# A change to a kernel

A Trainium2 kernel in raw Bass. Each change is traced through the code before it is run; then its result is given, and at the end why.

## The inputs

From the reference program:

~~~python
D_MODEL = 1024
BATCH = 1
SEQ = 512
DEPTH = 1
EPS = 1e-6
D_MIX = D_MODEL
GLA_HEADS = 4
GLA_DK = 64
GLA_DV = 128
GLA_WIDTH = GLA_HEADS * GLA_DV
GLA_QK_WIDTH = GLA_HEADS * GLA_DK
GLA_GATE_RANK = 16
GLA_GATE_NORMALIZER = 16.0
GLA_CHUNK = 64
SSD_HEADS = 8
SSD_HEAD_DIM = 64
SSD_WIDTH = SSD_HEADS * SSD_HEAD_DIM
SSD_GROUPS = 2
SSD_STATE = 64
SSD_CONV = 4
SSD_CHUNK = 128
SSD_BC_WIDTH = SSD_GROUPS * SSD_STATE
SSD_CONV_DIM = SSD_WIDTH + 2 * SSD_BC_WIDTH
IN_SIZES = (GLA_QK_WIDTH, GLA_QK_WIDTH, GLA_WIDTH, GLA_GATE_RANK, GLA_WIDTH,
            SSD_WIDTH, SSD_CONV_DIM, SSD_HEADS)
IN_TOTAL = (2 * GLA_QK_WIDTH + 2 * GLA_WIDTH + GLA_GATE_RANK
            + SSD_WIDTH + SSD_CONV_DIM + SSD_HEADS)
PEER_HEADS = 8
PEER_KEYS = 128
PEER_EXPERTS = PEER_KEYS * PEER_KEYS
PEER_TOPK = 16
PEER_DQ = 256
PEER_HALF = PEER_DQ // 2
PEER_BLOCK = 128
DEPTH_2 = 2
CHUNK = 64
N_A_LAYERS = DEPTH_2 // 2
N_B_LAYERS = DEPTH_2 - N_A_LAYERS
GMLP_BLOCK = 128
LN_EPS = 1e-5
def setup_inputs(seed=0):
    out = dict(first_inputs(seed))
    for name, value in second_inputs(seed + 1).items():
        if name != "x":
            out[name + "_2"] = value
    return out
def setup_inputs(seed=0):
    import zlib
    import numpy as np
    out = dict(_drawn_inputs(seed))
    spreads = {}
    factors = {'gla_norm_w': 3.313,
     'a_ln_b_2': 6.16,
     'ssd_conv_b': 3.333,
     'ssd_norm_w': 4.134,
     'norm_ffn_w': 3.382}
    for name, (base, spread) in spreads.items():
        noise = np.random.default_rng([zlib.crc32(name.encode()), seed]).standard_normal(out[name].shape)
        drawn = base * np.exp(spread * noise) if base else spread * noise
        out[name] = jnp.asarray(drawn.astype(out[name].dtype))
    for name, factor in factors.items():
        out[name] = (out[name] * factor).astype(out[name].dtype)
    return out
~~~

## The kernel

This version passes the check below. Parts that the changes do not touch are left out, as marked.

~~~python
import numpy as np
import concourse.bass as bass
from concourse import mybir
from contextlib import ExitStack
F32 = mybir.dt.float32
# ... lines 6 to 17 stand in the diff
COLS = {}
_n = 0
for _name, _k in (("mix", 8), ("ffn", 8), ("fin", 8), ("g2", 64), ("kv", 8), ("glab", 2), ("glan", 1),
                  ("cw", 24), ("cb", 6), ("dskip", 4), ("ssdn", 4), ("dtb", 1), ("alog", 1)):
    COLS[_name] = _n
    _n += _k
NVEC = _n
IN_A, IN_V, IN_R, IN_Z, W_OUT, W_Q, W_U, W_V = 0, 5, 9, 21, 23, 31, 47, 175
A_V, A_U, A_O, F0, W_K, W_V2, W_Q2, W_O2, F1, NT = 303, 311, 319, 327, 391, 399, 407, 415, 423, 487
# ... lines 27 to 34 left out
        self.sq, self.add, self.pe, self.act, self.dve, self.rs = sq, add, pe, act, dve, rs
def sum_counts():
    out, sq, add, pe, act, dve, rs = {}, 0, 0, 0, 0, 0, 0
    for name, n, how in SUMS:
        fixed = name in ("in", "av", "up0", "k", "up1")
        out[name] = Counts(sq, add, pe, act, dve, 2 if fixed else rs % 2)
        sq, add, rs = sq + n, add + n - 1, rs + (not fixed)
        pe, act, dve = pe + {"b": 1, "bt": 2, "s": 2}[how], act + {"b": 1, "bt": 2, "s": 2}[how], dve + {"b": 1, "bt": 2, "s": 2}[how]
    return out
def build_program(nc, A, out):
    ctx = ExitStack()
    def sb(name, shape, dt=F32, scope=None):
        return (scope or ctx).enter_context(nc.sbuf_tensor(name, shape, dt))
    def sem(name):
# ... lines 49 to 67 stand in the diff
    vec = sb("vec", [128, NVEC])
    warmb = sb("warmb", [128, 1])
    epsc = sb("epsc", [128, 1])
    leps = sb("leps", [128, 1])
    ps = [ctx.enter_context(nc.psum_tensor(f"ps{i}", [128, T], F32)) for i in range(8)]
    RS, RS4 = rsb[:, 2, :], rst4[:, 2, :]
    mixer = ExitStack()
# ... lines 75 to 106 left out
    Ss = sb("Ss", [128, 4, 256], scope=ssd)
    scm = sb("scm", [128, 2, T], scope=ssd)
    LT = sb("LT", [128, 4, T], scope=ssd)
    ce = sb("ce", [128, 2, T], scope=ssd)
# ... lines 111 to 121 stand in the diff
    sS = sb("sS", [128, 3, T], scope=top)
# ... lines 123 to 153 stand in the diff
    uT = sb("uTs", [128, 8, T], scope=ga)
    vn = sb("vn", [128, 4, 1024], scope=ga)
    mo = sb("mo", [128, 8, T], scope=ga)
# ... lines 157 to 160 left out
    ga.close()
    ff = ExitStack()
# ... lines 163 to 165 left out
    ff.close()
    at = ExitStack()
    kTs = sb("kTs", [128, 8, T], scope=at)
    qTs = sb("qTs", [128, 8, T], scope=at)
    vs = sb("vs", [128, 4, 1024], scope=at)
    bias = sb("bias", [128, 2, T], scope=at)
    sc_ = sb("sc_", [128, 3, 1280], scope=at)
    pt = sb("pt", [128, 2, 1280], scope=at)
# ... lines 174 to 180 stand in the diff
    s_vec = sem("s_vec")
    s_x = [sem(f"s_x{i}") for i in range(4)]
    s_const = sem("s_const")
    s_wd = [sem(f"s_wd{i}") for i in range(4)]
    s_wh, s_wl, s_wuse = sem("s_wh"), sem("s_wl"), sem("s_wuse")
    s_xt, s_xh, s_xlp, s_xld = sem("s_xt"), sem("s_xh"), sem("s_xlp"), sem("s_xld")
    s_sq, s_add, s_sum, s_root, s_rec = sem("s_sq"), sem("s_add"), sem("s_sum"), sem("s_root"), sem("s_rec")
    XL, XH, p_n, d_n, h_n = {}, {}, 0, 0, 0
    for name, engines in XS.items():
        XL[name], XH[name] = [], []
        for e in engines:
            p_n, d_n, h_n = p_n + (e == "P"), d_n + (e == "D"), h_n + 1
            XL[name].append((s_xlp, p_n) if e == "P" else (s_xld, d_n))
# ... lines 194 to 200 stand in the diff
        if n >= NT:
            return
        if n >= 4:
            sp.wait_ge(s_wl, n - 3)
        sp.dma_start(wraw[:, n % 4, :], tiles[n]).then_inc(s_wd[n % 4], 16)
    def split_hi(act, n):
        if n >= NT:
            return
        act.wait_ge(s_wd[n % 4], 16 * (n // 4 + 1))
        if n >= 4:
            act.wait_ge(s_wuse, n - 3)
        act.activation(wh[:, n % 4, :], wraw[:, n % 4, :], ACT.Copy).then_inc(s_wh, 1)
# ... lines 213 to 218 stand in the diff
    freed = {}
    def bank_free(pe, b):
        if b in freed:
            pe.wait_ge(*freed[b])
# ... lines 223 to 245 left out
    def pe_linear(pe, tile0, ms, banks, x, done, xh=None, xl=None, kcs=8, t0=0, each=None, first=()):
# ... lines 247 to 249 left out
        while i < len(ms):
# ... lines 251 to 253 left out
            for q in range(per):
                for g in group:
                    pe.wait_ge(s_wl, tile0 + per * g + q + 1)
                for k in range(8):
                    kc = 8 * q + k
                    if i == 0 and x is not None:
                        pe.wait_ge(*x[kc])
                    for g in group:
                        s = (tile0 + per * g + q) % 4
                        cs = slice(k * 128, k * 128 + 128)
                        mm = three(pe, ps[banks[g]][:, t0:T], wh[:, s, cs], wl[:, s, cs], xh[:, kc, t0:T],
                                   xl[:, kc, t0:T], kc == 0, kc == kcs - 1)
                        if k == 7:
                            mm.then_inc(s_wuse, 1)
# ... lines 268 to 272 left out
    def pe_linear_tok(pe, tile0, half, banks, x, done):
        for b in banks:
            bank_free(pe, b)
        for q in range(4):
            n = tile0 + 4 * half + q
            s = n % 4
            pe.wait_ge(s_wl, n + 1)
            for k in range(2):
                kc = 2 * q + k
# ... lines 282 to 317 left out
        freed[b] = (s_root, N[name].act + 1)
# ... lines 319 to 333 left out
        freed[b] = (s_root, N[name].act + k + 1)
# ... lines 335 to 353 left out
        freed[b] = (s_root, a.act + 2)
# ... lines 355 to 367 left out
    def warm_sqrt(act):
        act.activation(warmb[:, :], epsc[:, :], ACT.Sqrt)
    XT = [(n, c) for n in ("in",) for c in range(8)] + [("out", c) for c in (4, 5, 6, 7)]
# ... lines 371 to 374 left out
    def x_tmp_free(e, name, c):
        k = XTK[name, c]
        if k >= 4:
            n0, c0 = XT[k - 4]
# ... lines 379 to 474 left out
        elif step in (4, 5):
# ... lines 476 to 493 left out
    def gla_make_pe(pe, h):
# ... lines 495 to 498 left out
        for c in range(4):
            cs = slice(c * 128, c * 128 + 128)
            mm = pe.matmul(ps[5][:, cs], kin[r:r + 64, m, cs], qT[r:r + 64, m, cs], start=True, stop=True)
        mm.then_inc(s_am, 1)
        freed[5] = (s_ac, 4 * h + 4)
# ... lines 504 to 519 left out
        freed[6] = (s_go, 2 * h + 1)
# ... lines 521 to 542 left out
    def gla_step_dve(dve, step):
        if step < 2:
            m = step
            g3 = Gc[:, m, :].rearrange("p (c i) -> p c i", i=64)
# ... lines 547 to 555 left out
        elif step in (4, 5):
# ... lines 557 to 583 left out
    def gla_make_dve(dve, h):
# ... lines 585 to 590 left out
        for c in range(4):
            cs = slice(c * 128, c * 128 + 128)
# ... lines 593 to 638 left out
        act.activation(z, z, ACT.Exp, scale=-1.0).then_inc(s_dta, 1)
# ... lines 640 to 669 left out
    def in_dve(dve):
# ... lines 671 to 700 left out
        for m in range(2):
# ... lines 702 to 705 left out
            for c in range(8):
                cs = slice(c * 64, c * 64 + 64)
# ... lines 708 to 758 left out
    def ssd_pe(pe):
# ... lines 760 to 766 left out
        freed[5] = (s_sd, 2)
# ... lines 768 to 796 left out
        for g in range(2):
# ... lines 798 to 800 left out
            for c in range(4):
                cs = slice(c * 128, c * 128 + 128)
# ... lines 803 to 805 left out
        for h in range(8):
# ... lines 807 to 818 left out
            for c in range(4):
                cs = slice(c * 128, c * 128 + 128)
# ... lines 821 to 944 left out
    def ssd_make_dve(dve, h):
# ... lines 946 to 948 left out
        for c in range(4):
            cs = slice(c * 128, c * 128 + 128)
# ... lines 951 to 1005 left out
    s_top = sem("s_top")
    def top_count(m, tc, k):
        return 5 * (4 * m + tc) + k
# ... lines 1009 to 1046 left out
        freed[b] = (s_ss, m + 1)
# ... lines 1048 to 1055 left out
    def score_act(act, m):
        act.wait_ge(s_qs, m + 1)
        if m >= 3:
            act.wait_ge(s_top, top_count(m - 3, 3, 5))
        act.activation(sS[:, m % 3, :], ps[score_bank(m)][:, :], ACT.Copy).then_inc(s_ss, 1)
    def query_act(act):
        split_hi(act, W_Q + 4)
        split_hi(act, W_Q + 5)
        for m in range(16):
            if m >= 2:
                split_hi(act, W_Q + m + 4)
            act.wait_ge(s_wuse, W_Q + m + 1)
            if m >= 2:
                act.wait_ge(s_qs, m - 1)
            act.activation(qb[:, m % 2, :], ps[B_Q[m]][:, :], ACT.Copy).then_inc(s_qe, 1)
# ... lines 1071 to 1073 left out
    def query_dve(dve):
        for m in range(16):
            dve.wait_ge(s_ss, m + 1)
            for tc in range(4):
                src, rr = sS[:, m % 3, tc * 128:(tc + 1) * 128], sR[:, tc, :]
                a8, b8 = tv[:, tc, m, 0:8], tv[:, tc, m, 8:16]
                dve.max(a8, src).then_inc(s_top, 1)
                dve.wait_ge(s_top, top_count(m, tc, 1))
                dve.max_index(ti[:, tc, m, 0:8], a8, src).then_inc(s_top, 1)
                dve.match_replace(rr, a8, src, NEG).then_inc(s_top, 1)
                dve.wait_ge(s_top, top_count(m, tc, 3))
                dve.max(b8, rr).then_inc(s_top, 1)
                dve.wait_ge(s_top, top_count(m, tc, 4))
                dve.max_index(ti[:, tc, m, 8:16], b8, rr).then_inc(s_top, 1)
    def query_pool(pool):
        for m in range(16):
            split_lo(pool, W_Q + m + 4)
    s_sec, s_secx = sem("s_sec"), sem("s_secx")
    s_itp, s_it = sem("s_itp"), sem("s_it")
# ... lines 1093 to 1128 stand in the diff
            dve.tensor_tensor(c3, tv[:, tc, 2 * h, :].unsqueeze(2).to_broadcast([128, 16, 16]),
                              tv[:, tc, 2 * h + 1, :].unsqueeze(1).to_broadcast([128, 16, 16]),
                              ALU.add).then_inc(s_sec, 1)
            dve.wait_ge(s_sec, n + 1)
            dve.max(a8, cf).then_inc(s_sec, 1)
            dve.wait_ge(s_sec, n + 2)
            dve.max_index(bp[:, tc, h, 0:8], a8, cf).then_inc(s_sec, 1)
            dve.match_replace(c2, a8, cf, NEG).then_inc(s_sec, 1)
            dve.wait_ge(s_sec, n + 4)
# ... lines 1138 to 1204 stand in the diff
                mm.then_inc(s_itp, 1)
# ... lines 1206 to 1212 stand in the diff
                    for c in range(4):
# ... lines 1214 to 1362 stand in the diff
        for m in range(125):
            n = W_V + m
            pe.wait_ge(s_wl, n + 1)
            pe.wait_ge(s_hl, m + 1)
            for dc in range(8):
                cs = slice(dc * 128, dc * 128 + 128)
                mm = three(pe, ps[dc][:, SP:T], wh[:, n % 4, cs], wl[:, n % 4, cs], Hh[:, m % 3, :], Hl[:, m % 3, :],
                           m == 0, False)
            mm.then_inc(s_wuse, 1)
        pe.wait_ge(s_wl, W_V + 128)
        pe.wait_ge(s_hl, 128)
        for dc in range(8):
            cs = slice(dc * 128, dc * 128 + 128)
            for m in range(125, 128):
                n = W_V + m
                mm = three(pe, ps[dc][:, SP:T], wh[:, n % 4, cs], wl[:, n % 4, cs], Hh[:, m % 3, :], Hl[:, m % 3, :],
                           False, m == 127)
# ... lines 1380 to 1444 stand in the diff
    def fin_act(act):
        root_act(act, "fin", 5, 1.0 / 1024)
        for c in range(8):
            act.wait_ge(s_fin, c + 1)
            fold_hi(act, "av", c, hT, "g2", 0)
        for c in range(8):
            sum_square(act, "av", c, hT[:, c, :])
# ... lines 1452 to 1468 left out
    def gmlp_sp(sp):
        sp.wait_ge(s_hp, 8)
        sp.dma_start(lngb[:, :, :], A["rows"]).then_inc(s_ld, 16)
        sp.dma_start(wsT[:, :, :], A["wsT"]).then_inc(s_ld, 16)
# ... lines 1473 to 1483 stand in the diff
            x_lo(pool, "ao", c, mo[:, c, :])
        for n in range(A_O + 4, A_O + 12):
            split_lo(pool, n)
    def gating_pe(pe, g):
# ... lines 1488 to 1491 left out
        bank_free(pe, b)
# ... lines 1493 to 1496 left out
        freed[b] = (s_gt, 2 * g + 1)
# ... lines 1498 to 1510 left out
    def gmlp_act(act):
# ... lines 1512 to 1516 left out
        for half in range(2):
# ... lines 1518 to 1521 left out
            act.wait_ge(s_wuse, A_V + 4 * half + 4)
            for tc in range(4):
                act.activation(vn[:, tc, half * 512:(half + 1) * 512], ps[B_TOK[half][tc]][:, :],
                               ACT.Gelu_apprx_tanh, scale=RS4[:, tc:tc + 1]).then_inc(s_vn, 1)
# ... lines 1526 to 1530 left out
        for m in range(8):
            split_hi(act, A_U + m + 4)
            act.wait_ge(s_ue, m + 1)
            act.activation(uT[:, m, :], tmpb[:, m % 4, :], ACT.Gelu_apprx_tanh).then_inc(s_ug, 1)
        act.wait_ge(s_wuse, A_O)
# ... lines 1536 to 1540 left out
        for m in range(8):
# ... lines 1542 to 1545 left out
            act.wait_ge(s_wuse, A_O + m + 1)
# ... lines 1547 to 1554 left out
        for half in range(2):
# ... lines 1556 to 1609 left out
        before = {"up0": "mo", "k": "f0", "up1": "o2"}[name]
# ... lines 1611 to 1623 left out
    def ffn_sp(sp, layer):
        t0 = (F0, F1)[layer]
        for n in range(t0 + 8, t0 + 72):
            load_w(sp, n)
    def ffn_pool(pool, layer):
        t0 = (F0, F1)[layer]
        for n in range(t0 + 4, t0 + 68):
            split_lo(pool, n)
    def ffn_pe(pe, layer):
        up, sq_ = "up0" if layer == 0 else "up1", "f0" if layer == 0 else "f1"
        for half in range(2):
            t0 = ffn_tile(layer, half, False, 0)
# ... lines 1636 to 1648 left out
    def ffn_act(act, layer):
        up, sq_ = "up0" if layer == 0 else "up1", "f0" if layer == 0 else "f1"
        for half in range(2):
            t0 = ffn_tile(layer, half, False, 0)
# ... lines 1653 to 1680 left out
    def ffn_dve(dve, layer):
# ... lines 1682 to 1685 left out
        for half in range(2):
            t0 = ffn_tile(layer, half, False, 0)
# ... lines 1688 to 1772 left out
    def att_scores_dve(dve, h):
# ... lines 1774 to 1778 left out
        for I, (b, o) in enumerate(sc_where(h)):
            n = 128 * (I + 1)
            dve.tensor_tensor_reduce(out=sc_[:, i, OFF[I]:OFF[I] + n], in0=ps[b][:, o:o + n],
                                     in1=bias[:, ib, 512 - n:512], scale=1.0, scalar=NEG, op0=ALU.add, op1=ALU.max,
                                     accum_out=mx[:, i, 0, I:I + 1]).then_inc(s_scr, 1)
# ... lines 1784 to 1814 left out
        freed[b] = (s_pa, 2 * h + 1)
# ... lines 1816 to 1819 left out
        freed[b] = (s_pd, 2 * h + 2)
# ... lines 1821 to 1825 left out
        freed[b] = (s_pa, 2 * h + 2)
# ... lines 1827 to 1836 left out
        freed[5] = (s_at, m + 1)
# ... lines 1838 to 1868 left out
        for half in range(2):
# ... lines 1870 to 1891 left out
        for half in range(2):
# ... lines 1893 to 2027 left out
    block = ctx.enter_context(nc.Block())
# ... lines 2029 to 2050 left out
    at = np.cumsum([0, 256, 256, 512, 16, 512, 512, 768, 8])
    q, k, vv, gl, go, z, xbc, dt = (w[:, at[i]:at[i + 1]] for i in range(8))
# ... lines 2053 to 2076 left out
    rows = np.stack([v["a_ln_g_2"][0], v["a_ln_b_2"][0], v["a_b_s_2"][0].reshape(1024)], 0)
    a["rows"] = np.ascontiguousarray(np.broadcast_to(rows[None], (128, 3, 1024)))
    idx = np.clip(384 + np.arange(128)[:, None] - np.arange(512)[None, :], -256, 256) + 256
# ... lines 2080 to 2103 left out
~~~

## The check

Each version is built for the chip and then run in the instruction-level simulator with its race detector on. The run must end, and the outputs must be finite and agree with the reference within bounds. A version can fail by a data race, a semaphore race, a deadlock, NaN or inf, wrong values, a read of memory that it has not written, or a refusal by the build. The simulator fills memory that was never written with NaN and refuses most reads of bytes that still belong to an earlier tile. The race detector takes semaphore waits and drains, with what follows from them, as order. Queue order serves between TensorE's matmuls and transposes, except in the row-tile case below; on another engine it does not order a compute instruction's write after an earlier compute instruction's read, whatever the distance. It also counts as data races, when nothing orders them, two engines on one PSUM bank and 32-partition quadrant, reads included; two matmuls from different row tiles of one tiling mode into one bank and quadrant; and two Pool instructions in which different Q7 cores both read or both write the same 16 partitions, the cores being counted from each operand's start partition. A wait on an engine's compute instruction covers its earlier compute instructions. Most reads of SBUF or PSUM bytes last written under another tensor's name are refused, padding included.

## Change 1, to the kernel above

~~~diff
--- before.py
+++ after.py
@@ -6,12 +6,17 @@
 F32R = mybir.dt.float32r
 I32 = mybir.dt.int32
 U32 = mybir.dt.uint32
+BF16 = mybir.dt.bfloat16
 ALU = mybir.AluOpType
 ACT = mybir.ActivationFunctionType
 AX = mybir.AxisListType
 T = 512
 SP = 64
 ND = T - SP
+BW = 64
+NB = ND // BW
+NR = ND - 2 * BW
+V_ORDER = [124, 125, 126, 127] + list(range(124))
 EPS = 1e-6
 LN_EPS = 1e-5
 NEG = -3.0e38
@@ -49,19 +54,26 @@
         return ctx.enter_context(nc.semaphore(name))
     N = sum_counts()
     gA = nc.dram_tensor("gA_scratch", (128, 128, ND), F32, kind="Internal").ap()
-    gG = nc.dram_tensor("gG_scratch", (128, 128, ND), F32, kind="Internal").ap()
+    gG = nc.dram_tensor("gG_scratch", (128, 128, NR), F32, kind="Internal").ap()
     hT = sb("hT", [128, 8, T])
-    Xh = sb("Xh", [128, 8, T], F32R)
-    Xl = sb("Xl", [128, 8, T], F32R)
+    operand = ExitStack()
+    Xh = sb("Xh", [128, 8, T], F32R, scope=operand)
+    Xl = sb("Xl", [128, 8, T], F32R, scope=operand)
+    operand.close()
+    rows_ = ExitStack()
+    vgt = sb("vg", [128, 4, 1024], scope=rows_)
+    vat = sb("va", [128, 8, 512], scope=rows_)
+    rows_.close()
+    under = sb("under", [128, 2, 8, T])
     wraw = sb("wraw", [128, 4, 1024])
     wh = sb("wh", [128, 4, 1024], F32R)
     wl = sb("wl", [128, 4, 1024], F32R)
     tmpb = sb("tmpb", [128, 4, T])
     sqb = sb("sqb", [128, 2, T])
-    sqacc = sb("sqacc", [128, T])
+    sqdg = sb("sqdg", [128, 2, T])
+    sqacc, dg = sqdg[:, 0, :], sqdg[:, 1, :]
     rsb = sb("rsb", [128, 3, T])
     rst4 = sb("rst4", [128, 3, 4])
-    dg = sb("dg", [128, T])
     ident = sb("ident", [128, 128])
     ones = sb("ones", [128, 128])
     iota = sb("iota", [128, 128])
@@ -111,11 +123,14 @@
     ssd.close()
     mixer.close()
     peer = ExitStack()
-    iT = sb("iT", [128, 3, T], scope=peer)
     gl = sb("gl", [128, 4, ND], scope=peer)
-    idx = sb("idx", [128, 64], U32, scope=peer)
-    gsp = sb("gsp", [128, 64], scope=peer)
-    hid = sb("hid", [128, 64], scope=peer)
+    idx = sb("idx", [128, SP], U32, scope=peer)
+    gsp = sb("gsp", [128, SP], scope=peer)
+    hid = sb("hid", [128, SP], scope=peer)
+    turned = ExitStack()
+    iT = sb("iT", [128, 3, ND], scope=turned)
+    oha = sb("oh", [128, 2, 8, 128], scope=turned)
+    rest = sb("rest", [128, max(4, 3 * NR + 6 * ND - 3 * ND - 2048)], scope=turned)
     top = ExitStack()
     qb = sb("qb", [128, 2, T], scope=top)
     kb = sb("kb", [128, 16, 128], scope=top)
@@ -123,31 +138,28 @@
     sR = sb("sR", [128, 4, 128], scope=top)
     tv = sb("tv", [128, 4, 16, 16], scope=top)
     ti = sb("ti", [128, 4, 16, 16], U32, scope=top)
-    tif = sb("tif", [128, 2, 16, 16], scope=top)
+    tif = sb("tif", [128, 2, 16, 16], BF16, scope=top)
+    iob = sb("iob", [128, 16], BF16, scope=top)
     cand = sb("cand", [128, 2, 256], scope=top)
     cand2 = sb("cand2", [128, 2, 256], scope=top)
     bs_ = sb("bs_", [128, 4, 8, 16], scope=top)
     bp = sb("bp", [128, 4, 8, 16], U32, scope=top)
     bab = sb("bab", [128, 2, 128], U32, scope=top)
-    baf = sb("baf", [128, 2, 128], scope=top)
-    oh16 = sb("oh16", [128, 2, 2048], scope=top)
+    baf = sb("baf", [128, 2, 128], BF16, scope=top)
+    oh16 = sb("oh16", [128, 2, 2048], BF16, scope=top)
     slot = sb("slot", [128, 2, 3, 128], scope=top)
     den = sb("den", [128, 8], scope=top)
-    ef = sb("ef", [64, 128], scope=top)
-    eu = sb("eu", [64, 128], U32, scope=top)
+    ef = sb("ef", [SP, 128], scope=top)
+    eu = sb("eu", [SP, 128], U32, scope=top)
     top.close()
     gates = ExitStack()
-    gb = sb("gbuf", [128, 128, 128], scope=gates)
-    oh = sb("oh", [128, 8, 2, 128], scope=gates)
+    gb = sb("gbuf", [128, 2, 128, BW], scope=gates)
     gates.close()
+    turned.close()
     vst = ExitStack()
-    la = sb("la", [128, 4, ND], scope=vst)
-    lg = sb("lg", [128, 4, ND], scope=vst)
+    lg = sb("lg", [128, 3, NR], scope=vst)
     Hh = sb("Hh", [128, 3, ND], F32R, scope=vst)
     Hl = sb("Hl", [128, 3, ND], F32R, scope=vst)
-    vg = sb("vg", [128, 3, 1024], scope=vst)
-    va = sb("va", [128, 1024], scope=vst)
-    foldI = sb("foldI", [128, 64], scope=vst)
     vst.close()
     peer.close()
     ga = ExitStack()
@@ -174,7 +186,12 @@
     mx = sb("mx", [128, 3, 3, 4], scope=at)
     at.close()
     xrow = sqb[:, :, :].rearrange("p a t -> p (a t)")
-    fetch = [tmpb[:, 2 * i:2 * i + 2, :].rearrange("p a t -> p (a t)") for i in range(2)]
+    fetch = [b.rearrange("p a t -> p (a t)") for b in (tmpb[:, 0:2, :], tmpb[:, 2:4, :])]
+    oh = [[oha[:, w, :, :] for w in range(2)],
+          [b.rearrange("p a (t k) -> p (a t) k", k=128) for b in (rsb[:, 0:2, :], sqdg[:, :, :])]]
+    vg = [vgt[:, i, :] for i in range(4)]
+    va = vat[:, 0:2, :].rearrange("p a t -> p (a t)")
+    foldI = vat[:, 2, 0:SP]
     def col(name, i=0, lo=0, hi=128):
         c = COLS[name] + i
         return vec[lo:hi, c:c + 1]
@@ -194,7 +211,7 @@
             XH[name].append(h_n)
     v3 = A["v"].rearrange("(a b) d -> a b d", b=128)
     tiles = [A[name][i, :, :] for name in ("w_in", "w_out", "w_q", "uT") for i in range(A[name].shape[0])]
-    tiles += [v3[:, i, :] for i in range(128)]
+    tiles += [v3[:, i, :] for i in V_ORDER]
     tiles += [A[name][i, :, :] for name in ("a_in", "a_out", "up0", "w_k", "w_v2", "w_q2", "w_o2", "up1")
               for i in range(A[name].shape[0])]
     def load_w(sp, n):
@@ -213,6 +230,8 @@
     def split_lo(pool, n):
         if n >= NT:
             return
+        if n in (W_U + 4, A_V):
+            pool.wait_ge(s_wl, n)
         pool.wait_ge(s_wh, n + 1)
         pool.tensor_tensor(wl[:, n % 4, :], wraw[:, n % 4, :], wh[:, n % 4, :].bitcast(F32),
                            ALU.subtract).then_inc(s_wl, 1)
@@ -1093,36 +1112,44 @@
     s_idx, s_gsp = sem("s_idx"), sem("s_gsp")
     s_gl = sem("s_gl")
     s_ga4 = [sem(f"s_gs{i}") for i in range(4)]
-    s_oh, s_gm, s_gb, s_gst = sem("s_oh"), sem("s_gm"), sem("s_gb"), sem("s_gst")
-    s_rsum, s_rtp, s_rx, s_f = sem("s_rsum"), sem("s_rtp"), sem("s_rx"), [sem("s_f0"), sem("s_f1")]
+    s_oh, s_os = sem("s_oh"), sem("s_os")
+    s_gm, s_gb, s_gst = sem("s_gm"), sem("s_gb"), sem("s_gst")
+    s_rsum, s_rtp, s_rx = sem("s_rsum"), sem("s_rtp"), sem("s_rx")
+    s_f = [sem(f"s_f{i}") for i in range(len(fetch))]
     s_dot = sem("s_dot")
-    s_la = [sem(f"s_la{i}") for i in range(4)]
+    s_la, s_lg = [sem(f"s_la{i}") for i in range(4)], [sem(f"s_lg{i}") for i in range(3)]
     s_hm, s_hh, s_hl = sem("s_hm"), sem("s_hh"), sem("s_hl")
-    SEC = {6 + 7 * tc: tc for tc in range(4)}
-    TURN = {10 + 7 * tc: tc for tc in range(4)}
-    GATE, STORE = {}, {}
-    for tc in range(4):
-        at0, toks = (32, 50, 74, 99)[tc], range(max(SP, tc * 128), tc * 128 + 128, 8)
-        for k, x in enumerate(toks):
-            GATE[at0 + k] = x
-        for k in range(8):
-            STORE[at0 + len(toks) + k] = (tc, k)
-    DOT = {m: k for k, m in enumerate([m for m in range(32, 128) if m not in STORE][:64])}
-    ROWSUM, ROWTURN, LATE = 28, 30, 124
+    SEC = {}
+    for _tc in range(4):
+        for _i, _m in enumerate((0, 0, 1, 2, 2, 3, 4, 5, 6, 7, 8, 9)):
+            SEC.setdefault(3 + 10 * _tc + _m, []).append((_tc, _i))
+    EXPS = {3 + 10 * tc + 7: tc for tc in range(4)}
+    TURN = {3 + 10 * tc + 11: tc for tc in range(4)}
+    NG = ND // 8
+    GATE = {45 + k * 77 // NG: k for k in range(NG)}
+    GMUL = {m + 2: k for m, k in GATE.items()}
+    STORE = {}
+    for _b in range(NB - 2):
+        _last = max(m for m, k in GATE.items() if 8 * k < BW * (_b + 1))
+        for _i in range(2):
+            STORE[_last + 3 + _i] = (_b, _i)
+    ROWSUM, ROWTURN = 4, 6
+    DOT = {}
+    for _k in range(SP):
+        DOT.setdefault(46 + _k * 82 // SP, []).append(_k)
     SEC_N = 62
-    def sec_base(tc):
-        return SEC_N * tc
-    def second_dve(dve, tc):
-        k2, n = tc % 2, sec_base(tc)
-        if tc >= 2:
-            dve.wait_ge(s_it, tc - 1)
-        if tc == 2:
-            dve.wait_ge(s_gsp, 32)
-            dve.wait_ge(s_idx, 34)
-        dve.wait_ge(s_top, top_count(15, tc, 5))
-        dve.tensor_copy(tif[:, k2, :, :], ti[:, tc, :, :]).then_inc(s_sec, 1)
-        n += 1
-        for h in range(8):
+    def second_dve(dve, tc, part):
+        k2, n0 = tc % 2, SEC_N * tc
+        if part == 0:
+            if tc >= 2:
+                dve.wait_ge(s_it, tc - 1)
+            if tc == 2:
+                dve.wait_ge(s_gsp, 16 * (128 // SP))
+                dve.wait_ge(s_idx, 2 + 16 * (128 // SP))
+            dve.wait_ge(s_top, top_count(15, tc, 5))
+            dve.tensor_copy(tif[:, k2, :, :], ti[:, tc, :, :]).then_inc(s_sec, 1)
+        if part < 8:
+            h, n = part, n0 + 1 + 6 * part
             cf, c2 = cand[:, h % 2, :], cand2[:, h % 2, :]
             c3 = cf.rearrange("p (a b) -> p a b", b=16)
             a8, b8 = bs_[:, tc, h, 0:8], bs_[:, tc, h, 8:16]
@@ -1138,67 +1165,82 @@
             dve.max(b8, c2).then_inc(s_sec, 1)
             dve.wait_ge(s_sec, n + 5)
             dve.max_index(bp[:, tc, h, 8:16], b8, c2).then_inc(s_sec, 1)
-            n += 6
-        bflat = bp[:, tc, :, :].rearrange("p h k -> p (h k)")
-        dve.wait_ge(s_sec, n)
-        dve.tensor_scalar(bab[:, 0, :], bflat, 4, None, ALU.logical_shift_right).then_inc(s_sec, 1)
-        dve.tensor_scalar(bab[:, 1, :], bflat, 15, None, ALU.bitwise_and).then_inc(s_sec, 1)
-        dve.wait_ge(s_sec, n + 2)
-        dve.tensor_copy(baf[:, :, :], bab[:, :, :]).then_inc(s_sec, 1)
-        n += 3
-        for w in range(2):
-            o3 = oh16[:, w, :].rearrange("p (s a) -> p s a", a=16)
+        b3, g = bs_[:, tc, :, :], slot[:, k2, 2, :]
+        g3 = g.rearrange("p (h k) -> p h k", k=16)
+        if part == 7:
+            dve.wait_ge(s_sec, n0 + 49)
+            dve.tensor_tensor(g3, b3, b3[:, :, 0:1].to_broadcast([128, 8, 16]), ALU.subtract).then_inc(s_sec, 1)
+            bflat = bp[:, tc, :, :].rearrange("p h k -> p (h k)")
+            dve.tensor_scalar(bab[:, 0, :], bflat, 4, None, ALU.logical_shift_right).then_inc(s_sec, 1)
+            dve.tensor_scalar(bab[:, 1, :], bflat, 15, None, ALU.bitwise_and).then_inc(s_sec, 1)
+            dve.wait_ge(s_sec, n0 + 52)
+            dve.tensor_copy(baf[:, :, :], bab[:, :, :]).then_inc(s_sec, 1)
+            if tc == 0:
+                dve.tensor_copy(iob[:, :], iota[:, 0:16]).then_inc(s_iob, 1)
+        def equal(w):
+            dve.wait_ge(s_sec, n0 + 53)
+            if w == 0 and tc == 0:
+                dve.wait_ge(s_iob, 1)
+            dve.tensor_tensor(oh16[:, w, :].rearrange("p (s a) -> p s a", a=16),
+                              baf[:, w, :].unsqueeze(2).to_broadcast([128, 128, 16]),
+                              iob[:, :].unsqueeze(1).to_broadcast([128, 128, 16]), ALU.is_equal).then_inc(s_sec, 1)
+        def times(w):
             o4 = oh16[:, w, :].rearrange("p (h k a) -> p h k a", k=16, a=16)
-            dve.wait_ge(s_sec, n)
-            dve.tensor_tensor(o3, baf[:, w, :].unsqueeze(2).to_broadcast([128, 128, 16]),
-                              iota[:, 0:16].unsqueeze(1).to_broadcast([128, 128, 16]), ALU.is_equal).then_inc(s_sec, 1)
-            dve.wait_ge(s_sec, n + 1)
+            dve.wait_ge(s_sec, n0 + (54, 56)[w])
             dve.tensor_tensor(o4, o4, tif[:, k2, w:16:2, :].unsqueeze(2).to_broadcast([128, 8, 16, 16]),
                               ALU.mult).then_inc(s_sec, 1)
-            dve.wait_ge(s_sec, n + 2)
-            dve.tensor_reduce(slot[:, k2, w, :], o3, AX.X, ALU.add).then_inc(s_sec, 1)
-            n += 3
-        b3 = bs_[:, tc, :, :]
-        g = slot[:, k2, 2, :]
-        g3 = g.rearrange("p (h k) -> p h k", k=16)
-        dve.tensor_tensor(g3, b3, b3[:, :, 0:1].to_broadcast([128, 8, 16]), ALU.subtract).then_inc(s_sec, 1)
-        n += 1
-        dve.wait_ge(s_secx, tc + 1)
-        dve.tensor_reduce(den[:, :], g3, AX.X, ALU.add).then_inc(s_sec, 1)
-        dve.wait_ge(s_sec, n + 1)
-        dve.reciprocal(den[:, :], den[:, :]).then_inc(s_sec, 1)
-        dve.wait_ge(s_sec, n + 2)
-        dve.tensor_tensor(g3, g3, den[:, :].unsqueeze(2).to_broadcast([128, 8, 16]), ALU.mult).then_inc(s_sec, 1)
-        if tc == 0:
-            dve.wait_ge(s_sec, SEC_N)
-            dve.scalar_tensor_tensor(out=ef[:, :], in0=slot[0:64, 0, 0, :], scalar=128.0, in1=slot[0:64, 0, 1, :],
-                                     op0=ALU.mult, op1=ALU.add).then_inc(s_idx, 1)
-            dve.wait_ge(s_idx, 1)
-            dve.tensor_copy(eu[:, :], ef[:, :]).then_inc(s_idx, 1)
+        def total(w):
+            dve.wait_ge(s_sec, n0 + (55, 57)[w])
+            dve.tensor_reduce(slot[:, k2, w, :], oh16[:, w, :].rearrange("p (s a) -> p s a", a=16), AX.X,
+                              ALU.add).then_inc(s_sec, 1)
+        if part == 8:
+            equal(0)
+            times(0)
+        elif part == 9:
+            equal(1)
+            times(1)
+        elif part == 10:
+            total(0)
+            total(1)
+        elif part == 11:
+            dve.wait_ge(s_secx, tc + 1)
+            dve.tensor_reduce(den[:, :], g3, AX.X, ALU.add).then_inc(s_sec, 1)
+            dve.wait_ge(s_sec, n0 + 60)
+            dve.reciprocal(den[:, :], den[:, :]).then_inc(s_sec, 1)
+            dve.wait_ge(s_sec, n0 + 61)
+            dve.tensor_tensor(g3, g3, den[:, :].unsqueeze(2).to_broadcast([128, 8, 16]), ALU.mult).then_inc(s_sec, 1)
+            if tc == 0:
+                dve.wait_ge(s_sec, SEC_N)
+                dve.scalar_tensor_tensor(out=ef[:, :], in0=slot[0:SP, 0, 0, :], scalar=128.0, in1=slot[0:SP, 0, 1, :],
+                                         op0=ALU.mult, op1=ALU.add).then_inc(s_idx, 1)
+                dve.wait_ge(s_idx, 1)
+                dve.tensor_copy(eu[:, :], ef[:, :]).then_inc(s_idx, 1)
+    s_iob = sem("s_iob")
     def gate_bank(q):
         return 5 + q % 3
-    TOKS = list(range(SP, T))
-    GN = {t: i for i, t in enumerate(TOKS)}
+    def gate_pe(pe, i):
+        k, j = i // 8, i % 8
+        b = gate_bank(i // 4)
+        if i % 4 == 0:
+            bank_free(pe, b)
+        if j < 4:
+            pe.wait_ge(s_oh, 3 * k + 2)
+            pe.wait_ge(s_os, 4 * k + j + 1)
+        else:
+            pe.wait_ge(s_oh, 3 * k + 3)
+        pe.matmul(ps[b][:, (i % 4) * 128:(i % 4 + 1) * 128], oh[k % 2][0][:, j, :], oh[k % 2][1][:, j, :], start=True,
+                  stop=True).then_inc(s_gm, 1)
+        freed[b] = (s_gb, i // 4 + 1)
     def up_pe(pe):
         def each(m, kc):
-            x = GATE.get(m - 1)
-            if x is None:
-                return
-            i = GN[x + kc]
-            b = gate_bank(i // 4)
-            o = oh[:, i % 8, :, :]
-            if i % 4 == 0:
-                bank_free(pe, b)
-            pe.wait_ge(s_oh, 2 * i + 2)
-            pe.matmul(ps[b][:, (i % 4) * 128:(i % 4 + 1) * 128], o[:, 0, :], o[:, 1, :], start=True,
-                      stop=True).then_inc(s_gm, 1)
-            freed[b] = (s_gb, i // 4 + 1)
+            if m in GMUL:
+                gate_pe(pe, 8 * GMUL[m] + kc)
         for m in range(128):
             pe_linear(pe, W_U, [m], B_U, None, lambda g: (s_gl, g + 1), t0=SP, each=each)
             if m in TURN:
                 tc = TURN[m]
                 b = gate_bank(tc)
-                pe.wait_ge(s_sec, sec_base(tc) + SEC_N)
+                pe.wait_ge(s_sec, SEC_N * (tc + 1))
                 bank_free(pe, b)
                 for w in range(3):
                     mm = pe.transpose(ps[b][:, w * 128:(w + 1) * 128], slot[:, tc % 2, w, :], ident[:, :])
@@ -1206,7 +1248,7 @@
                 freed[b] = (s_it, tc + 1)
             if m == ROWTURN:
                 x3 = fetch[0].rearrange("p (c t) -> p c t", t=128)
-                pe.wait_ge(s_rsum, 2)
+                pe.wait_ge(s_rsum, 128 // SP)
                 for half in range(2):
                     b = 6 + half
                     bank_free(pe, b)
@@ -1214,149 +1256,174 @@
                         mm = pe.transpose(ps[b][:, c * 128:(c + 1) * 128], x3[:, 4 * half + c, :], ident[:, :])
                     mm.then_inc(s_rtp, 1)
                     freed[b] = (s_rx, half + 1)
+    def gate_half(i):
+        return (i // BW + NB) % 2, i % BW
     def gate_copy(act, q):
-        t0 = TOKS[4 * q]
-        tc, tl = t0 // 128, t0 % 128
+        half, at = gate_half(4 * q)
+        block = 4 * q // BW
         act.wait_ge(s_gm, 4 * q + 4)
         if q == 0:
             act.wait_ge(s_it, 4)
-        if tc:
-            act.wait_ge(s_gst, 16 * 8 * tc)
-        act.activation(gb[:, :, tl:tl + 4].rearrange("p i t -> p t i"),
-                       ps[gate_bank(q)][:, :].rearrange("p (t i) -> p t i", t=4), ACT.Copy).then_inc(s_gb, 1)
+        if block >= 2:
+            act.wait_ge(s_gst, 16 * 4 * (block - 1))
+        p4 = ps[gate_bank(q)][:, :].rearrange("p (t i) -> p t i", t=4)
+        g4 = gb[:, half, :, at:at + 4]
+        if q % 2 == 0:
+            act.activation(g4.rearrange("p i t -> p t i"), p4, ACT.Copy).then_inc(s_gb, 1)
+        else:
+            act.activation(g4, p4.rearrange("p t i -> p i t"), ACT.Copy).then_inc(s_gb, 1)
     def up_act(act):
         for m in range(128):
-            x = GATE.get(m - 1)
-            if x is not None:
-                gate_copy(act, GN[x] // 4)
             split_hi(act, W_U + m + 4)
-            if x is not None:
-                gate_copy(act, GN[x] // 4 + 1)
             act.wait_ge(s_wuse, W_U + m + 1)
             if m >= 4:
                 act.wait_ge(s_ga4[m % 4], 16 * (m // 4))
             act.activation(gl[:, m % 4, :], ps[B_U[m]][:, SP:T], ACT.Gelu).then_inc(s_gl, 1)
-            if m in SEC:
-                tc = SEC[m]
+            if m in GMUL:
+                gate_copy(act, 2 * GMUL[m])
+                gate_copy(act, 2 * GMUL[m] + 1)
+            if m in GATE:
+                k = GATE[m]
+                act.wait_ge(s_oh, 3 * k + 1)
+                for j in range(4):
+                    t = 8 * k + j
+                    o = oh[k % 2][0][:, j, :]
+                    act.activation(o, o, ACT.Copy, scale=iT[:, 2, t:t + 1]).then_inc(s_os, 1)
+            if m in EXPS:
+                tc = EXPS[m]
                 g = slot[:, tc % 2, 2, :]
-                act.wait_ge(s_sec, sec_base(tc) + SEC_N - 3)
+                act.wait_ge(s_sec, SEC_N * tc + 50)
                 act.activation(g, g, ACT.Exp).then_inc(s_secx, 1)
             if m in TURN:
                 tc = TURN[m]
+                lo = max(tc * 128, SP)
                 act.wait_ge(s_itp, tc + 1)
-                act.activation(iT[:, :, tc * 128:(tc + 1) * 128],
-                               ps[gate_bank(tc)][:, 0:384].rearrange("p (w t) -> p w t", w=3),
-                               ACT.Copy).then_inc(s_it, 1)
+                if lo < tc * 128 + 128:
+                    act.activation(iT[:, :, lo - SP:tc * 128 + 128 - SP],
+                                   ps[gate_bank(tc)][:, 0:384].rearrange("p (w t) -> p w t", w=3)[:, :, lo - tc * 128:128],
+                                   ACT.Copy).then_inc(s_it, 1)
+                else:
+                    act.activation(warmb[:, :], epsc[:, :], ACT.Copy).then_inc(s_it, 1)
             if m == ROWTURN:
                 for half in range(2):
                     act.wait_ge(s_rtp, half + 1)
                     act.activation(xrow[:, half * 512:(half + 1) * 512], ps[6 + half][:, :],
                                    ACT.Copy).then_inc(s_rx, 1)
-            if m == LATE:
-                for k in range(3):
-                    hh_act(act, k)
+            if m >= 126:
+                hh_act(act, m - 126)
     def up_dve(dve):
         for m in range(128):
-            if m in SEC:
-                second_dve(dve, SEC[m])
+            split_lo(dve, W_U + m + 4)
             if m == ROWSUM:
                 x3 = fetch[0].rearrange("p (c t) -> p c t", t=128)
                 for c in (6, 7):
                     dve.wait_ge(*XL["q"][c])
-                for s in range(2):
-                    dve.tensor_tensor(x3[:, :, 64 * s:64 * s + 64], Xh[:, :, 0:SP].bitcast(F32),
+                for s in range(128 // SP):
+                    dve.tensor_tensor(x3[:, :, SP * s:SP * s + SP], Xh[:, :, 0:SP].bitcast(F32),
                                       Xl[:, :, 0:SP].bitcast(F32), ALU.add).then_inc(s_rsum, 1)
+            for tc, part in SEC.get(m, ()):
+                second_dve(dve, tc, part)
             if m in GATE:
-                for k in range(8):
-                    t = GATE[m] + k
-                    i = GN[t]
-                    o = oh[:, i % 8, :, :]
-                    if i == 0:
-                        dve.wait_ge(s_it, 4)
-                    if i >= 8:
-                        dve.wait_ge(s_gm, i - 7)
-                    dve.tensor_scalar(o[:, 0, :], iota[:, :], iT[:, 0, t:t + 1], iT[:, 2, t:t + 1], ALU.is_equal,
-                                      ALU.mult).then_inc(s_oh, 1)
-                    dve.tensor_scalar(o[:, 1, :], iota[:, :], iT[:, 1, t:t + 1], None, ALU.is_equal).then_inc(s_oh, 1)
-            if m in DOT:
-                k = DOT[m]
-                g = fetch[k % 2]
-                dve.wait_ge(s_f[k % 2], 16 * (k // 2 + 1))
+                k = GATE[m]
+                if k == 0:
+                    dve.wait_ge(s_it, 4)
+                if k >= 2:
+                    dve.wait_ge(s_gm, 8 * (k - 1))
+                for w in range(2):
+                    dve.tensor_tensor(oh[k % 2][w], iota[:, :].unsqueeze(1).to_broadcast([128, 8, 128]),
+                                      iT[:, w, 8 * k:8 * k + 8].unsqueeze(2).to_broadcast([128, 8, 128]),
+                                      ALU.is_equal).then_inc(s_oh, 1)
+                o = oh[k % 2][0][:, 4:8, :]
+                dve.wait_ge(s_oh, 3 * k + 1)
+                dve.tensor_tensor(o, o, iT[:, 2, 8 * k + 4:8 * k + 8].unsqueeze(2).to_broadcast([128, 4, 128]),
+                                  ALU.mult).then_inc(s_oh, 1)
+            for k in DOT.get(m, ()):
+                f = k % len(fetch)
+                dve.wait_ge(s_f[f], 16 * (k // len(fetch) + 1))
                 if k == 0:
                     dve.wait_ge(s_rx, 2)
-                dve.tensor_tensor_reduce(out=g, in0=g, in1=xrow, scale=1.0, scalar=0.0, op0=ALU.mult, op1=ALU.add,
-                                         accum_out=hid[:, k:k + 1]).then_inc(s_dot, 1)
-            if m == LATE:
-                for k in range(3):
-                    h_dve(dve, k)
-    def row_gather(pool, k):
-        if k == 0:
-            pool.wait_ge(s_idx, 34)
-        if k < 2:
-            pool.wait_ge(s_rtp, 2)
-        else:
-            pool.wait_ge(s_dot, k - 1)
-        pool.indirect_dma_start(out=fetch[k % 2], out_offset=None, in_=A["un"],
-                                in_offset=bass.IndirectOffsetOnAxis(ap=idx[:, k:k + 1], axis=0)).then_inc(s_f[k % 2], 16)
+                dve.tensor_tensor_reduce(out=fetch[f], in0=fetch[f], in1=xrow, scale=1.0, scalar=0.0, op0=ALU.mult,
+                                         op1=ALU.add, accum_out=hid[:, k:k + 1]).then_inc(s_dot, 1)
+            if m >= 125:
+                h_mul(dve, m - 125)
+            if m >= 126:
+                h_lo(dve, m - 126)
     def up_pool(pool):
-        for m in range(128):
-            split_lo(pool, W_U + m + 4)
-            if m == ROWTURN:
-                row_gather(pool, 0)
-                row_gather(pool, 1)
-            if m in DOT and 0 < DOT[m] < 63:
-                row_gather(pool, DOT[m] + 1)
+        nf = len(fetch)
+        pool.wait_ge(s_idx, 2 + 16 * (128 // SP))
+        pool.wait_ge(s_rtp, 2)
+        for k in range(SP):
+            if k >= nf:
+                pool.wait_ge(s_dot, k - nf + 1)
+            pool.indirect_dma_start(out=fetch[k % nf], out_offset=None, in_=A["un"],
+                                    in_offset=bass.IndirectOffsetOnAxis(ap=idx[:, k:k + 1], axis=0)).then_inc(s_f[k % nf], 16)
     def store_act(sp, m):
         sp.wait_ge(s_gl, m + 1)
         sp.dma_start(gA[m, :, :], gl[:, m % 4, :]).then_inc(s_ga4[m % 4], 16)
-    def load_h(sp, m):
-        i = m % 4
-        if m == 0:
-            sp.wait_ge(s_gst, 16 * 32)
-        if m >= 4:
-            sp.wait_ge(s_hl, m - 3)
+    def load_lg(sp, j):
+        if j >= 3:
+            sp.wait_ge(s_hm, 2 * (j - 3) + 1)
+        else:
+            sp.wait_ge(s_gm, ND)
+            sp.wait_ge(s_gst, 16 * 4 * (NB - 2))
+        sp.dma_start(lg[:, j % 3, :], gG[V_ORDER[j], :, :]).then_inc(s_lg[j % 3], 16)
+    def load_la(sp, j):
+        m = V_ORDER[j]
+        sp.wait_ge(s_hl, j - 3)
         sp.wait_ge(s_ga4[m % 4], 16 * (m // 4 + 1))
-        sp.dma_start(la[:, i, :], gA[m, :, :]).then_inc(s_la[i], 16)
-        sp.dma_start(lg[:, i, :], gG[m, :, :]).then_inc(s_la[i], 16)
+        sp.dma_start(gl[:, j % 4, :], gA[m, :, :]).then_inc(s_la[j % 4], 16)
     def up_sp(sp):
         for m in range(128):
             load_w(sp, W_U + m + 8)
-            if m:
+            if 0 < m < 125:
                 store_act(sp, m - 1)
-            if m == 6:
-                for s in range(2):
-                    rows, cs = slice(64 * s, 64 * s + 64), slice(64 * s, 64 * s + 64)
+            if m == 123:
+                for j in range(3):
+                    load_lg(sp, j)
+            if m == 14:
+                for s in range(128 // SP):
+                    rows, cs = slice(SP * s, SP * s + SP), slice(SP * s, SP * s + SP)
                     sp.wait_ge(s_idx, 2)
                     sp.dma_start(idx[rows, :], eu[:, cs]).then_inc(s_idx, 16)
                     sp.wait_ge(s_sec, SEC_N)
-                    sp.dma_start(gsp[rows, :], slot[0:64, 0, 2, cs]).then_inc(s_gsp, 16)
+                    sp.dma_start(gsp[rows, :], slot[0:SP, 0, 2, cs]).then_inc(s_gsp, 16)
             if m in STORE:
-                tc, k = STORE[m]
-                lo = max(SP, tc * 128)
-                bs = slice(16 * k, 16 * k + 16)
-                sp.wait_ge(s_gb, (GN[tc * 128 + 127] + 1) // 4)
-                sp.dma_start(gG.rearrange("b a t -> a b t")[:, bs, lo - SP:(tc + 1) * 128 - SP],
-                             gb[:, bs, lo - tc * 128:128]).then_inc(s_gst, 16)
-            if m == LATE:
-                for k in range(4):
-                    load_h(sp, k)
-                for k in range(4, 7):
-                    load_h(sp, k)
-        store_act(sp, 127)
-    def h_dve(dve, m):
-        i, j = m % 4, m % 3
-        dve.wait_ge(s_la[i], 32 * (m // 4 + 1))
-        dve.tensor_tensor(la[:, i, :], la[:, i, :], lg[:, i, :], ALU.mult).then_inc(s_hm, 1)
-        dve.wait_ge(s_hh, m + 1)
-        dve.tensor_tensor(Hl[:, j, :], la[:, i, :], Hh[:, j, :].bitcast(F32), ALU.subtract).then_inc(s_hl, 1)
-    def hh_act(act, m):
-        act.wait_ge(s_hm, m + 1)
-        if m >= 3:
-            act.wait_ge(s_wuse, W_V + m - 2)
-        act.activation(Hh[:, m % 3, :], la[:, m % 4, :], ACT.Copy).then_inc(s_hh, 1)
-    s_hid, s_vg, s_va = sem("s_hid"), [sem(f"s_vg{i}") for i in range(3)], sem("s_va")
+                block, i = STORE[m]
+                half, _ = gate_half(BW * block)
+                sp.wait_ge(s_gb, BW * (block + 1) // 4)
+                for piece in (2 * i, 2 * i + 1):
+                    bs = slice(32 * piece, 32 * piece + 32)
+                    sp.dma_start(gG.rearrange("b a t -> a b t")[:, bs, BW * block:BW * (block + 1)],
+                                 gb[:, half, bs, :]).then_inc(s_gst, 16)
+        for j in (4, 5):
+            load_lg(sp, j - 1)
+            load_la(sp, j)
+        load_lg(sp, 5)
+    def h_mul(dve, j):
+        i, n = j % 4, V_ORDER[j]
+        if j < 4:
+            dve.wait_ge(s_gl, n + 1)
+        else:
+            dve.wait_ge(s_la[i], 16 * (j // 4))
+        if j == 0:
+            dve.wait_ge(s_gb, ND // 4)
+        dve.wait_ge(s_lg[j % 3], 16 * (j // 3 + 1))
+        dve.tensor_tensor(gl[:, i, 0:NR], gl[:, i, 0:NR], lg[:, j % 3, :], ALU.mult).then_inc(s_hm, 1)
+        late = gl[:, i, NR:ND].rearrange("p (h t) -> p h t", h=2)
+        dve.tensor_tensor(late, late, gb[:, :, n, :], ALU.mult).then_inc(s_hm, 1)
+    def hh_act(act, j):
+        act.wait_ge(s_hm, 2 * j + 2)
+        if j >= 3:
+            act.wait_ge(s_wuse, W_V + j - 2)
+        act.activation(Hh[:, j % 3, :], gl[:, j % 4, :], ACT.Copy).then_inc(s_hh, 1)
+    def h_lo(dve, j):
+        dve.wait_ge(s_hh, j + 1)
+        dve.tensor_tensor(Hl[:, j % 3, :], gl[:, j % 4, :], Hh[:, j % 3, :].bitcast(F32), ALU.subtract).then_inc(s_hl, 1)
+    s_hid, s_vg, s_va = sem("s_hid"), [sem(f"s_vg{i}") for i in range(4)], sem("s_va")
     s_vm, s_hp = sem("s_vm"), sem("s_hp")
-    VADD = {m: (m - 6) // 3 * 2 + (m - 6) % 3 for m in range(6, 102) if m % 3 != 2}
+    VADD = {}
+    for _k in range(SP):
+        VADD.setdefault(4 + _k * 116 // SP, []).append(_k)
     def down_pe(pe):
         for b in range(8):
             bank_free(pe, b)
@@ -1380,65 +1447,67 @@
                 if dc == 7:
                     mm.then_inc(s_wuse, 1)
             if dc == 0:
-                pe.wait_ge(s_va, 64)
-                pe.wait_ge(s_hid, 3)
-            pe.matmul(ps[dc][:, 0:SP], va[:, cs], foldI[:, :], start=True, stop=True).then_inc(s_vm, 1)
+                pe.wait_ge(s_va, SP)
+                pe.wait_ge(s_hid, 1 + 128 // SP)
+            pe.matmul(ps[dc][:, 0:SP], va[:, cs], FOLD, start=True, stop=True).then_inc(s_vm, 1)
             freed[dc] = (s_hp, dc + 1)
+    FOLD = foldI if SP < 128 else ident[:, :]
     def down_act(act):
-        act.wait_ge(s_dot, 64)
+        act.wait_ge(s_dot, SP)
         act.activation(hid[:, :], hid[:, :], ACT.Gelu).then_inc(s_hid, 1)
-        for m in range(125):
+        for m in range(128):
             split_hi(act, W_V + m + 4)
-            hh_act(act, m + 3)
-        warm_sqrt(act)
-        for m in range(125, 128):
-            split_hi(act, W_V + m + 4)
+            if m + 2 < 128:
+                hh_act(act, m + 2)
+            if m == 126:
+                warm_sqrt(act)
         for dc in range(8):
             act.wait_ge(s_hp, dc + 1)
             sum_square(act, "fin", dc, hT[:, dc, :])
     def down_dve(dve):
-        dve.wait_ge(s_hid, 1)
-        dve.wait_ge(s_gsp, 32)
-        dve.tensor_tensor(hid[:, :], hid[:, :], gsp[:, :], ALU.mult).then_inc(s_hid, 1)
-        dve.tensor_tensor(foldI[:, :], ident[:, 0:64], ident[:, 64:128], ALU.add).then_inc(s_hid, 1)
-        for m in range(125):
-            if m in VADD:
-                k = VADD[m]
-                dve.wait_ge(s_vg[k % 3], 16 * (k // 3 + 1))
+        for m in range(128):
+            if m + 3 < 128:
+                h_mul(dve, m + 3)
+            if m + 4 < 128:
+                split_lo(dve, W_V + m + 4)
+            if m == 2:
+                dve.wait_ge(s_hid, 1)
+                dve.wait_ge(s_gsp, 16 * (128 // SP))
+                dve.tensor_tensor(hid[:, :], hid[:, :], gsp[:, :], ALU.mult).then_inc(s_hid, 1)
+                if SP < 128:
+                    dve.wait_ge(s_wuse, W_V)
+                    dve.tensor_tensor(foldI, ident[:, 0:SP], ident[:, SP:2 * SP], ALU.add).then_inc(s_hid, 1)
+            for k in VADD.get(m, ()):
+                dve.wait_ge(s_vg[k % 4], 16 * (k // 4 + 1))
                 if k == 0:
                     dve.wait_ge(s_hid, 2)
-                    dve.tensor_scalar(va[:, :], vg[:, 0, :], hid[:, 0:1], None, ALU.mult).then_inc(s_va, 1)
+                    dve.tensor_scalar(va, vg[0], hid[:, 0:1], None, ALU.mult).then_inc(s_va, 1)
                 else:
                     dve.wait_ge(s_va, k)
-                    dve.scalar_tensor_tensor(out=va[:, :], in0=vg[:, k % 3, :], scalar=hid[:, k:k + 1], in1=va[:, :],
-                                             op0=ALU.mult, op1=ALU.add).then_inc(s_va, 1)
-            h_dve(dve, m + 3)
+                    dve.scalar_tensor_tensor(out=va, in0=vg[k % 4], scalar=hid[:, k:k + 1], in1=va, op0=ALU.mult,
+                                             op1=ALU.add).then_inc(s_va, 1)
+            if m + 2 < 128:
+                h_lo(dve, m + 2)
         for dc in range(8):
             dve.wait_ge(s_vm, dc + 1)
             dve.tensor_tensor(hT[:, dc, :], hT[:, dc, :], ps[dc][:, :], ALU.add).then_inc(s_hp, 1)
             if dc:
                 sum_add(dve, "fin", dc)
-    def v_gather(pool, k):
-        if k >= 64:
-            return
-        if k == 0:
-            pool.wait_ge(s_gst, 16 * 32)
-        if k >= 3:
-            pool.wait_ge(s_va, k - 2)
-        pool.indirect_dma_start(out=vg[:, k % 3, :], out_offset=None, in_=A["v"],
-                                in_offset=bass.IndirectOffsetOnAxis(ap=idx[:, k:k + 1], axis=0)).then_inc(s_vg[k % 3], 16)
     def down_pool(pool):
-        v_gather(pool, 0)
-        v_gather(pool, 1)
-        for m in range(128):
-            if m in VADD:
-                v_gather(pool, VADD[m] + 2)
-            split_lo(pool, W_V + m + 4)
+        pool.wait_ge(s_wuse, W_V)
+        for k in range(SP):
+            if k >= 4:
+                pool.wait_ge(s_va, k - 3)
+            pool.indirect_dma_start(out=vg[k % 4], out_offset=None, in_=A["v"],
+                                    in_offset=bass.IndirectOffsetOnAxis(ap=idx[:, k:k + 1], axis=0)).then_inc(s_vg[k % 4], 16)
+        for n in range(A_V, A_V + 4):
+            split_lo(pool, n)
     def down_sp(sp):
         for m in range(128):
             load_w(sp, W_V + m + 8)
-            if m < 125 and m + 7 < 128:
-                load_h(sp, m + 7)
+            if m + 6 < 128:
+                load_lg(sp, m + 6)
+                load_la(sp, m + 6)
     s_fin = sem("s_fin")
     def fin_pe(pe):
         root_pe(pe, "fin", 5)
@@ -1473,11 +1542,12 @@
         for n in range(A_V + 8, A_O + 16):
             load_w(sp, n)
     def gmlp_pool(pool):
+        for n in range(A_V + 4, A_V + 8):
+            split_lo(pool, n)
         pool.wait_ge(s_ld, 32)
-        pool.wait_ge(*XL["av"][7])
         pool.memset(wsT[64:128, :, 0:64], 0.0).then_inc(s_ws, 1)
         pool.wait_ge(s_ws, 1)
-        for n in range(A_V + 4, A_U + 12):
+        for n in range(A_V + 8, A_U + 12):
             split_lo(pool, n)
         for c in range(0, 8, 2):
             pool.wait_ge(s_gt, 2 * c + 2)
~~~

### Trace

Step 1, the hunks in order.
- Constants: BF16, BW=64, NB=7, NR=320, V_ORDER=[124..127, 0..123].
- Buffers: gG shrinks to NR columns. Xh/Xl lie in a scope that closes, and vg/va lie over them, with `under` covering both. sqacc and dg merge into sqdg.
- Peer scope: iT holds ND columns, `oha`, `rest` and a two-half gb appear, `la` goes, lg has 3 slots, and tif/baf/oh16/iob are BF16.
- Aliases: oh[1] lies on rsb[0:2] and sqdg. The v tiles follow V_ORDER.
- split_lo: handover waits at W_U+4 and A_V.
- Up phase: top-k in parts, gates in groups of 8, s_os and s_iob, stores in blocks, splits on DVE, gathers on Pool.
- Down phase: h_mul, hh_act and h_lo replace h_dve. down_pe's tail changes only its s_va/s_hid counts and FOLD. down_act's loop is rewritten.
- gmlp_pool: four splits move before the memset, and the XL wait goes.

Step 2, space. Xh and Xl take 16 KiB each. vg takes 4*1024*4 = 16 KiB and va 8*512*4 = 16 KiB, and `under` reserves 2*8*512*4 = 32 KiB, so later tensors start past both. The vst set needs 3*320+6*448 = 3648 words; iT plus oha have 1344+2048 = 3392, and `rest` has 256. The sum is exactly 3648, so lg/Hh/Hl end where gb begins. That matters because h_mul still reads gb, and it holds.

Step 3, is s_wl single-valued across engines? query_pool ends at W_Q+19 = W_U+3. DVE begins with W_U+4 and waits `s_wl` >= W_U+4. up_dve ends at W_U+131 = W_V+3, down_dve continues with W_V+4 to W_V+127, then Pool's A_V waits for `s_wl` >= A_V. Both handovers are ordered.

Step 4, the gates. GATE[k] = 45+k*77//56: k=0 at 45, k=28 at 83, k=55 at 120. GMUL is two later, last at 122. For k>=2 DVE waits `s_gm` >= 8(k-1), which frees the oh[k%2] pair. ACT scales j=0..3 after s_oh 3k+1; DVE scales 4..7 after the same value, giving 3k+3. PE waits 3k+2 together with s_os 4k+j+1 for the low half and 3k+3 for the high half. The DVE increments are in order, so these values are sound. gb: block 2 begins at column 128 of the ND and ACT waits s_gst 64, the four pieces of block 0. Blocks 5 and 6 go to halves (5+7)%2=0 and 1, matching `late` with h=2. s_iob is created before second_dve is called.

Step 5, lg over iT. load_lg 0..2 waits s_gm 448, and PE's last gate matmul followed s_os and s_oh, so the readers are done. It also waits s_gst 16*4*5 = 320, the stores of five blocks. Both close the access.

Step 6, h rows. h_mul(0) takes row 124 straight from gl slot 0 after s_gl 125. Up stores stop at row 123, at m=124. load_la(4) reads row 0 into slot 0 after s_hl 1; j=127 reads row 123 into slot 3 after s_hl 124. Slots and counts agree. In up, hh_act runs at m=126 and 127 for j=0 and 1.

Step 7, does the down pipeline end? The unchanged PE part runs `for m in range(125)`, each trip waiting `s_hl` m+1 and incrementing s_wuse. After it s_wuse stands at W_V+125. Then PE executes `pe.wait_ge(s_wl, W_V + 128)` and `pe.wait_ge(s_hl, 128)`, and only inside the dc loop at dc==7 does it increment s_wuse for tiles 125, 126 and 127.
ACT's new loop is `split_hi(act, W_V + m + 4)` followed by `if m + 2 < 128: hh_act(act, m + 2)`.
- m=0: split_hi(W_V+4) waits s_wuse W_V+1, the use of tile W_V. PE needs s_hl 1, from hh_act(0), done in up. hh_act(2) follows. Good.
- m=60: split_hi(W_V+64) waits W_V+61; PE tile 60 needs s_hl 61, from hh_act(60), issued at m=58. Good.
- m=124: split_hi(W_V+128) waits W_V+125, which PE reaches with its last ordinary trip. hh_act(126) then waits W_V+124. Good.
- m=125: split_hi(W_V+129) waits `act.wait_ge(s_wuse, n - 3)` = W_V+126, the use of tile 125. hh_act(127) comes after it.

Step 8, can anything else raise s_wuse to W_V+126? Tile 125's use lies behind s_hl 128. The 128th s_hl increment is h_lo(127), which waits `s_hh` >= 128. That increment is hh_act(127), which stands behind split_hi(W_V+129) on ACT's own queue. The early-out `n >= NT` does not apply: A_V+1 = 304 and NT = 487. The cycle is closed: ACT waits for PE, PE for DVE, DVE for ACT. In the former code the lead was three: hh_act(127) ran at m=124, before the splits of 125..127. The lead of two breaks this.

Step 9, the count base. up_act waits `s_wuse` W_U+m+1 after tile m, so one increment per tile holds and W_V+125 is exact before PE's tail.

Step 10, gmlp_pool. The splits A_V+4..A_V+7 come directly before `pool.memset(wsT[64:128...])`. The memset's cores count from partition 64, so core 0 writes 64-79, which core 4 writes in a split. `pool.wait_ge(s_ld, 32)` follows DMAs that SP issues after load_w(A_V+7), which waits s_wl only to A_V+4. The last four splits are therefore not ordered before the memset. The Trainium skill's GPSIMD page says consecutive Pool instructions are no barrier between the cores. By the check's rule this would be a Pool data race, but it stands after the down phase, which is never finished.

Step 11, other new accesses. va and vg overwrite Xh/Xl after Pool's s_wuse W_V, when up's matmuls are complete; foldI waits the same. va is first written from vg[0] after that gather. PE's s_hid 3 covers Gelu, gate product and fold. DVE operands here are SBUF, with BF16 inputs allowed and float32 reduction output. Nothing found.

Step 12, weighing. The stall of steps 7 and 8 rests on printed lines, holds on every schedule, and comes before the memset of step 10. The forecast is a deadlock near the end of the down projection, with ACT at split_hi(W_V+129), PE at s_hl 128 and DVE at s_hh 128. The Pool race ranks second.

Verdict before the run: it deadlocks (chance of passing: 3 in 100).

### Result

The version deadlocked.

~~~text
DeadlockException: Deadlock detected!
simulate(): machine quiescent with 39 timeline(s) still parked — deadlock:
  core 0 I-10701: parked on SemWait { wait: SyncWait { sync_type: semaphore, id: 198, ant_name: Some("s_hh"), wait_mode: sem_ge_imm, wait_value: Some(128), wait_reg: None }, receive_overhead_ns: 7 }
  core 0 I-1591: parked on SemWait { wait: SyncWait { sync_type: semaphore, id: 111, ant_name: Some("s_wl"), wait_mode: sem_ge_imm, wait_value: Some(305), wait_reg: None }, receive_overhead_ns: 0 }
  core 0 I-21613: parked on SemWait { wait: SyncWait { sync_type: semaphore, id: 199, ant_name: Some("s_hl"), wait_mode: sem_ge_imm, wait_value: Some(128), wait_reg: None }, receive_overhead_ns: 29 }
[cut]
~~~

## Trying a fix

Steps 7 and 8 found this: `s_hh` 128 is the wait of h_lo(127) on DVE, `s_hl` 128 is PE's wait before its tail, and `s_wl` 305 fits SP's load_w(308), A_V+5. The message is cut, so ACT's `s_wuse` 301 is not shown. Step 10's memset must be ordered too.

~~~diff
--- before.py
+++ after.py
@@ -1457,7 +1457,7 @@
         act.activation(hid[:, :], hid[:, :], ACT.Gelu).then_inc(s_hid, 1)
         for m in range(128):
-            split_hi(act, W_V + m + 4)
             if m + 2 < 128:
                 hh_act(act, m + 2)
+            split_hi(act, W_V + m + 4)
             if m == 126:
                 warm_sqrt(act)
@@ -1546,4 +1546,5 @@
             split_lo(pool, n)
         pool.wait_ge(s_ld, 32)
+        pool.wait_ge(s_wl, A_V + 8)
         pool.memset(wsT[64:128, :, 0:64], 0.0).then_inc(s_ws, 1)
         pool.wait_ge(s_ws, 1)
~~~

`hh_act(127)` now needs only `s_hm` 256 and `s_wuse` W_V+125, both reached before PE's tail; `split_hi(W_V+129)` follows it. For smaller m, h_mul(m+2) comes a DVE trip earlier, so no new cycle arises. Waiting `s_wl` A_V+8 covers all of Pool's earlier instructions before the memset. The counts are unchanged. The remaining risk is a fault in the later phases that the deadlock hid, or wrong values; a pass is likelier than not. Chance of passing: 79 in 100.

The patched version passed the check.

The pass confirms that the two edits together remove the deadlock and leave no race that the check reports; it tested neither edit alone, and the patched version was not run on a chip. The swap cures the cycle with no added wait. It places the split of tile W_V+m+4 behind `hh_act(act, m + 2)` on every trip that has one (m up to 125), though only m = 125 needs it. The new wait gives up the memset's overlap with four splits.

## Why change 1 failed

The rule comes from the code: an operand whose consumer must release a buffer may not stand, on its engine's queue, behind a wait for that release. The starting kernel was protected by a lead of three: `hh_act(act, m + 3)` stood within its 125 trips, ahead of the last splits. The Trainium skill's page on debugging hangs names unsatisfiable semaphore waits as a cause of hangs, so a chip would likely hang too (not run).

The memset has its own rule: two Pool instructions in which different Q7 cores both read or both write the same 16 partitions need a wait or an explicit drain between them. Before the change the splits from A_V+4 on came after the memset and its `s_ws` wait.

The trace in hindsight. The forecast was right. Steps 7 and 8 decided it, and the message confirms the PE and DVE waits that step 12 named.

Step 10's second fault, the splits A_V+4 to A_V+7 unordered before the memset, was never reached in the failing run. The patched version does not have it: it adds `pool.wait_ge(s_wl, A_V + 8)`. No run shows that race alone.

To carry over. When a software pipeline's lead is shortened or two loops are merged, check the last trips: a prefetch that waits for a buffer's release must not stand before the operand that the consumer needs for that release, above all where the consumer's tail releases several slots only at its end.
